# A change to a kernel

A Trainium2 kernel in raw Bass. Each change is traced through the code before it is run; then its result is given, and at the end why.

## The inputs

From the reference program:

~~~python
D_MODEL = 1024
BATCH = 1
SEQ = 512
DEPTH = 1
MLA_HEADS = 8
MLA_NOPE = 64
MLA_ROPE = 32
MLA_V = 64
MLA_Q_LORA = 512
MLA_KV_LORA = 256
DIL_HEADS = 8
DIL_HEAD_DIM = 64
DIL_PATTERNS = ((128, 1), (512, 4), (2048, 16))
DIL_WIDTH = DIL_HEADS * DIL_HEAD_DIM
MIX_WIDTH = MLA_HEADS * MLA_V + DIL_WIDTH
IN_COLS = MLA_Q_LORA + MLA_KV_LORA + MLA_ROPE + 3 * DIL_WIDTH
SPLITS = (MLA_Q_LORA,
          MLA_Q_LORA + MLA_KV_LORA,
          MLA_Q_LORA + MLA_KV_LORA + MLA_ROPE,
          MLA_Q_LORA + MLA_KV_LORA + MLA_ROPE + DIL_WIDTH,
          MLA_Q_LORA + MLA_KV_LORA + MLA_ROPE + 2 * DIL_WIDTH)
D_FF = 2816
CONV_WIDTH = 3
ROPE_THETA = 10000.0
EPS = 1e-6
Q_BLOCK = 128
NEG_INF = -1e30
DEPTH_2 = 2
MIX_WIDTH_2 = D_MODEL
DA_WIDTH = MIX_WIDTH_2 // 2
SC_WIDTH = MIX_WIDTH_2 // 4
LRU_WIDTH = MIX_WIDTH_2 - DA_WIDTH - SC_WIDTH
DA_HEAD_DIM = 64
DA_HEADS = DA_WIDTH // (2 * DA_HEAD_DIM)
NUM_BUCKETS = 32
MAX_DISTANCE = 128
SUBLN_EPS = 1e-5
SC_KERNEL = 3
def setup_inputs(seed=0):
    out = dict(first_inputs(seed))
    for name, value in second_inputs(seed + 1).items():
        if name != "x":
            out[name + "_2"] = value
    return out
def setup_inputs(seed=0):
    import zlib
    import numpy as np
    out = dict(_drawn_inputs(seed))
    spreads = {}
    factors = {'g_mix_norm': 5.883,
     'g_q_lat': 8.0,
     'g_kv_lat': 3.434,
     'g_mla_q_nope': 8.0,
     'g_mla_q_pe': 8.0,
     'g_mla_k_nope': 8.0,
     'g_mla_k_pe': 8.0,
     'g_dil_q': 8.0,
     'g_dil_k': 8.0,
     'b_conv': 4.054,
     'ffn1_norm_2': 4.244,
     'lam_k1_2': 5.199,
     'lam_k2_2': 8.0,
     'subln_gain_2': 20.081,
     'lru_conv_b_2': 113.392,
     'lru_ba_2': 200.0,
     'lru_bx_2': 200.0,
     'ffn2_norm_2': 6.284,
     'final_norm_2': 20.871,
     'lru_wa_2': 28.008,
     'lru_lambda_2': 25.312,
     'lru_conv_w_2': 8.0,
     'lru_wx_2': 8.0}
    for name, (base, spread) in spreads.items():
        noise = np.random.default_rng([zlib.crc32(name.encode()), seed]).standard_normal(out[name].shape)
        drawn = base * np.exp(spread * noise) if base else spread * noise
        out[name] = __import__('jax').numpy.asarray(drawn.astype(out[name].dtype))
    for name, factor in factors.items():
        out[name] = (out[name] * factor).astype(out[name].dtype)
    return out
~~~

## The kernel

This version passes the check below. Parts that the changes do not touch are left out, as marked.

~~~python
from contextlib import ExitStack
import math
import numpy as np
import concourse.bass as bass
from concourse import mybir
from concourse.alu_op_type import AluOpType as ALU
ACT = mybir.ActivationFunctionType
F32 = mybir.dt.float32
F32R = mybir.dt.float32r
I32 = mybir.dt.int32
P = 128
S = 512
D = 1024
DT = D // P
# ... lines 15 to 42 left out
UNIT = {name: n for n, name in enumerate(UNITS)}
# ... lines 44 to 56 left out
AT = {name: v for v, name in enumerate(STREAM)}
# ... lines 58 to 67 left out
STORED = {name: v for v, name in enumerate(stored_order())}
U_ALL = len(STORED)
def column_plan():
    at, n = {}, 0
# ... lines 72 to 74 left out
        at[name] = n
# ... lines 76 to 78 left out
    at, n = {}, 0
# ... lines 80 to 82 left out
        at[name] = n
# ... lines 84 to 87 left out
CONST = {name: n * P for n, name in enumerate(("ident", "ones", "perm64", "permq"))}
# ... lines 89 to 111 left out
    def inc(self, kind, *step, by=1):
        if kind not in self.sems:
            self.sems[kind] = self.ctx.enter_context(self.nc.semaphore("s_" + kind))
        self.count[kind] = self.count.get(kind, 0) + by
        if self.built:
            assert self.value[step] == (kind, self.count[kind]), (kind, step)
        else:
            assert step not in self.value, step
            self.value[step] = (kind, self.count[kind])
        return self.sems[kind], by
    def land(self, kind, *step):
        return self.inc(kind, *step, by=16)
    def at(self, *step):
        if not self.built:
            return None, 0
        kind, v = self.value[step]
        return self.sems[kind], v
# ... lines 129 to 133 left out
def build(nc, wstream, ada_in, x_in, pos_in, cols_in, layer_in, const_in, strip_in, bucket_in, rel_in, lru_in, y_out):
    scratch = nc.dram_tensor("bias_by_distance", (8, 640), F32, kind="Internal").ap()
    strips_dram = nc.dram_tensor("bias_strips", (8, P, S), F32, kind="Internal").ap()
    with ExitStack() as ctx:
        sig = Signals(nc, ctx)
        inc, land, at = sig.inc, sig.land, sig.at
        top = [-(-nc.sbuf_base // 64) * 64]
        def place(name, shape, dt=F32, where=None):
            if where is None:
                where = top[0]
                top[0] += -(-int(np.prod(shape[1:])) * 4 // 32) * 32
                assert top[0] <= nc.sbuf_usable_end, name
            return nc.alloc_sbuf_tensor_at(name, shape, dt, offset=where)
        raw = [place(f"raw{s}", [P, UB, P]) for s in range(2)]
        whi = [place(f"whi{s}", [P, UB, P], F32R) for s in range(2)]
        wlo = [place(f"wlo{s}", [P, UB, P], F32R) for s in range(2)]
        x = place("x", [P, DT, S])
        ahi = place("ahi", [P, DT, S], F32R)
        alo = place("alo", [P, DT, S], F32R)
        big = top[0]
        hhi = place("hhi", [P, FT, S], F32R)
# ... lines 155 to 161 stand in the diff
        mod = place("mod", [P, 48])
        gcol = place("gcol", [P, 16])
        small = place("small", [P, 16])
        own = place("own", [P, 16])
# ... lines 166 to 172 stand in the diff
        stat = [place(f"stat{s}", [P, 16]) for s in range(4)]
        ps = ctx.enter_context(nc.psum_tensor("ps", [P, 8, S], F32))
        early = region("early", 0, [P, ADA_EARLY, UB, P])
        c32 = region("c32", 33.25, [P, DT, 32])
        part = [region(f"part{i}", 42 + 0.5 * i, [P, 2 * P]) for i in range(4)]
        lat_hi, lat_lo = region("lat_hi", 0, [P, 4, S], F32R), region("lat_lo", 4, [P, 4, S], F32R)
        zq, zk = region("zq", 0, [P, 4, S]), region("zk", 4, [P, 4, S])
        kpe = region("kpe", 8, [P, S])
        qn, qp, kn = region("qn", 17, [P, 4, S]), region("qp", 21, [P, 2, S]), region("kn", 4, [P, 4, S])
        qt, kt_ = region("qt", 9, [P, 8, S]), region("kt", 17, [P, 8, S])
        q_turned = region("q_turned", 35.5, [P, 2, S])
        mla_out = [(region(f"mla_hi{i}", 9 + 2 * i, [P, S], F32R), region(f"mla_lo{i}", 10 + 2 * i, [P, S], F32R)) for i in range(4)]
        vt, zv = region("vt", 25, [P, 4, S]), region("zv", 17, [P, 4, S])
        sin_dil, cos_dq, cos_dk = (region(name, 29 + n, [P, S]) for n, name in enumerate(("sin_dil", "cos_dq", "cos_dk")))
        strip_row = region("strip_row", 32, [P, S])
# ... lines 188 to 190 left out
        sin_mla, cos_q, cos_k = (region(name, 37 + n, [P, S]) for n, name in enumerate(("sin_mla", "cos_q", "cos_k")))
# ... lines 192 to 196 left out
        seed_of = {"q": region("seed_q", 40, [P, S]), "kv": rstd, "z": region("seed_z", 21, [P, S])}
        r_of = {"q": region("r_q", 40, [P, S], F32R), "kv": place("r_kv", [P, S], F32R, at_rstd), "z": region("r_z", 21, [P, S], F32R)}
# ... lines 199 to 238 left out
        def C(name, w=P):
            return const[:, CONST[name]:CONST[name] + w]
# ... lines 241 to 244 left out
        def bank(b, m=P, n=S, lo=0):
            return ps[lo:lo + m, b, 0:n]
# ... lines 247 to 291 left out
        def pe_program(pe):
            def mm3(out, s, b, m, rhi, rlo, start, stop, home=None):
                wh, wl = (w[:, b, 0:m] for w in home or (whi[s], wlo[s]))
                pe.matmul(out, wh, rhi, start=start, stop=False)
                pe.matmul(out, wl, rhi, start=False, stop=False)
                return pe.matmul(out, wh, rlo, start=False, stop=stop)
            def unit(u, banks, inputs, parts, order=range(DT), width=P):
                pe.wait_ge(*at("lo", u))
                for kt in order:
                    if inputs:
                        pe.wait_ge(*at(*inputs(kt)))
                    for m in range(2):
                        hi, lo = parts(kt)
                        ins = mm3(bank(banks[m]), u % 2, kt * 2 + m, P, hi, lo, kt == order[0], kt == order[-1], (hi_of(u), lo_of(u)))
                ins.then_inc(*inc("unit", "unit", u))
            def a_parts(kt):
# ... lines 308 to 313 stand in the diff
                pe.matmul(bank(6), C("ones"), rstd[:], start=True, stop=False)
                pe.wait_ge(*at("x_sq", key, DT - 1))
                pe.matmul(bank(6), C("ones"), sq[1][:], start=False, stop=True).then_inc(*inc("total", "total", key))
            def ada_rows(a):
                k = EARLY.index(a)
                pe.wait_ge(*at("early", a))
                if k >= 2:
                    pe.wait_ge(*at("ada_copy", EARLY[k - 2]))
                for kt in range(DT):
                    g = 32 * (kt % 4)
                    ins = pe.matmul(ps[g:g + 32, ROW_BANK[k % 2], 0:2 * P], c32[:, kt, :], early[:, a, 2 * kt:2 * kt + 2, :].rearrange("p b n -> p (b n)"),
                                    start=(kt < 4), stop=(kt >= 4))
                ins.then_inc(*inc("ada_rows", "ada_rows", a))
            def ada_columns(a):
                k = EARLY.index(a)
# ... lines 329 to 334 left out
            def warm(n):
                for _ in range(n):
                    pe.matmul(bank(7), C("ones"), x[:, 0, :], start=True, stop=True)
# ... lines 338 to 345 left out
            def ada_sums(a, b):
                pe.wait_ge(*at("ada_sum", a))
                for m in range(2):
                    ins = pe.transpose(ps[:, b, P * m:P * (m + 1)], acc(a)[:, P * m:P * (m + 1)], C("ident"))
# ... lines 350 to 353 left out
            pe.matmul(bank(1), C("ones")[0:1, :], tmp[1][0:1, :], start=True, stop=True).then_inc(*inc("pos", "pos"))
            ada_rows(4)
            pe.wait_ge(*at("x_added", DT - 1))
            total(3, "x")
# ... lines 358 to 382 left out
            for l in range(LAYERS):
                pe.wait_ge(*at("lam_products", l))
                ins = pe.matmul(ps[:, 1, 2 * l:2 * l + 2], C("ones")[0:64, :], lsmall[l][0:64, 0:2], start=True, stop=True)
# ... lines 386 to 400 left out
            pe.wait_ge(*at("rstd", "x"))
# ... lines 402 to 409 left out
            def product(t):
# ... lines 411 to 434 left out
                for n, (wh, wl, hi, lo) in enumerate(blocks):
# ... lines 436 to 481 left out
            def head_scores(h, *free):
# ... lines 483 to 488 left out
                if h > 0:
                    pe.wait_ge(*at("top", h - 1))
# ... lines 491 to 494 left out
            def pair_scores(p, step):
                if step == 0:
                    pe.wait_ge(*at("head", ("z", p - 4)))
                    pe.wait_ge(*at("head", ("z", p)))
                    pe.wait_ge(*(at("pair_top", p - 1, 1) if p > 4 else at("top", 7)))
# ... lines 500 to 506 left out
            def head_values(h, *free):
# ... lines 508 to 513 left out
                for j in range(4):
                    ins = pe.transpose(ps[:, 4, P * j:P * (j + 1)], src[:, P * j:P * (j + 1)], C("ident"))
                ins.then_inc(*inc("values", "values", h))
            def head_turn(h, banks):
                maps = E[h % 2] if h < 8 else E_pair[h // 2][h % 2]
                pe.wait_ge(*(at("exp", h) if h < 8 else at("norm", h)))
                for b in banks:
# ... lines 521 to 526 left out
                    for j in range(4):
                        if KAT[j][0] == b:
                            for i in range(j, 4):
                                src, to = QAT[i][2] + P * j, KAT[j][1] + P * (i - j)
                                ins = pe.transpose(ps[:, (3, 4, 3)[b], to:to + P], maps[:, src:src + P], C("ident"))
# ... lines 532 to 556 left out
            def pair_features(p):
                pe.wait_ge(*at("otok", p))
                for i in range(4):
                    ins = pe.transpose(ps[:, 5, P * i:P * (i + 1)], otok1[:, P * i:P * (i + 1)], C("ident"))
# ... lines 561 to 575 left out
            for n, t in enumerate(PROJECTED):
# ... lines 577 to 604 left out
            for h in range(8):
                z_half(h + 2, 0, 6, ("moved", ("z", h + 1 if h else 0)) if h < 7 else ("tile", ("z", 8)))
                if h == 0:
                    pe.wait_ge(*at("moved", ("z", 1)))
                    statistics(("z", 0), ("z", 1))
                    scale(("kn", 2), 0, ("top", 0))
# ... lines 611 to 722 left out
                pe.wait_ge(*at("sh_part"))
                pe.wait_ge(*at("x_wo", 5))
                for m in range(2):
                    ins = pe.matmul(ps[:, 4, m:m + 1], sh_part[:, P * m:P * m + P], ONE_32ND, start=True, stop=True)
                ins.then_inc(*inc("sh_mm", "sh_mm"))
            first_gate_unit()
            def feed_forward(f, a_key, before, root):
                for i in range(HALF):
                    g, v = UNIT["gate" + f, i], UNIT["up" + f, i]
                    if f == "c" and i == 1:
                        for m in range(2):
                            pe.wait_ge(*at("first_gate", m))
                    else:
                        for m in range(2):
                            pe.wait_ge(*(at("gate_out", f, i - 1, m) if i else at(*before[m])))
# ... lines 738 to 745 stand in the diff
                    if f == "c" and i in (2, 4, 6, 8):
                        ada_sums(19 + i // 2, 7)
                for c in range(4):
                    banks = (2 * (c % 2), 2 * (c % 2) + 1)
                    for m in range(2):
                        if c >= 2:
                            pe.wait_ge(*at("x_" + f, 2 * (c - 2) + m))
                        else:
                            pe.wait_ge(*at("gate_out" if c == 0 else "up_out", f, HALF - 1, m))
                    for part in range(3):
                        u = UNIT["down" + f, 3 * c + part]
                        n = min(8, FT - 8 * part)
                        pe.wait_ge(*at("lo", u))
                        if u == len(UNITS) - 1:
                            for m in range(2):
# ... lines 761 to 764 left out
                            continue
                        for kt in range(n):
                            t = 8 * part + kt
                            if c == 0:
                                pe.wait_ge(*at("hidden", f, t))
                            for m in range(2):
                                ins = mm3(bank(banks[m]), u % 2, kt * 2 + m, P, hhi[:, t, :], hlo[:, t, :], t == 0, t == FT - 1)
                        ins.then_inc(*inc("unit", "unit", u))
            feed_forward("c", "conv", [("x_wo", 0), ("x_wo", 1), ("x_wo", 2), ("x_wo", 4)], False)
            def layer(l):
                before = "x_c" if l == 0 else "x_20"
                feed_forward(f"1{l}", f"1{l}", [(before, 4 + n) for n in range(4)], True)
                in2 = [UNIT[f"in2{l}", n] for n in IN2_ORDER]
                for c in range(2):
                    for m in range(2):
# ... lines 780 to 787 stand in the diff
                    if n % 4 == 0:
                        pe.wait_ge(*at("lo", u))
                    if n == 0:
                        pe.wait_ge(*at("rstd", f"in2{l}"))
                    if n % 2 == 0 and n >= 4:
                        pe.wait_ge(*at("z2", l, 2 * IN2_ORDER[c - 1] + m))
                    for kt in range(4 * half, 4 * half + 4):
                        ins = mm3(bank(6 + m), u % 2, kt * 2 + m, P, ahi[:, kt, :], alo[:, kt, :], kt == 0, kt == DT - 1)
                    if n % 4 == 3:
                        ins.then_inc(*inc("unit", "unit", u))
                    elif half:
                        ins.then_inc(*inc("tile_mm", "z2_mm", l, 2 * IN2_ORDER[c] + m))
                def scores(h, step):
                    if step == 0:
                        pe.wait_ge(*at("z2", l, h))
# ... lines 803 to 813 left out
                def values(h, *free):
# ... lines 815 to 817 left out
                    for j in range(4):
                        ins = pe.transpose(ps[:, 4, P * j:P * (j + 1)], z2[:, 8 + h, P * j:P * (j + 1)], C("ident"))
                    ins.then_inc(*inc("values", "values2", l, h))
                def turn(h, banks, *free):
                    for step in free:
                        pe.wait_ge(*at(*step))
                    for b in banks:
                        pe.wait_ge(*(at("turned2", l, h, 0) if b == 2 else at("prob2", l, h)))
                        for j in range(4):
                            if KAT[j][0] == b:
                                for i in range(j, 4):
                                    src, to = QAT[i][2] + P * j, KAT[j][1] + P * (i - j)
                                    ins = pe.transpose(ps[:, (3, 4, 3)[b], to:to + P], EE[h % 2][0][:, src:src + P], C("ident"))
# ... lines 831 to 844 left out
                def features(h):
                    pe.wait_ge(*at("otok", l, h))
                    for i in range(4):
                        ins = pe.transpose(ps[:, 5, P * i:P * (i + 1)], otok[:, P * i:P * (i + 1)], C("ident"))
# ... lines 849 to 954 left out
            for l in range(LAYERS):
                layer(l)
            total_last("end", "x_21")
        def act_program(act):
            def split(u):
                act.wait_ge(*at("raw", AT[UNITS[u]]))
                if u == N_UP:
                    act.wait_ge(*at("pair_mix", 7))
                elif u >= 2:
                    act.wait_ge(*at("unit", u - 2))
                act.activation(hi_of(u)[:], raw[AT[UNITS[u]] % 2][:], ACT.Copy).then_inc(*inc("hi", "hi", u))
            def root(b, key):
                if key != "x":
                    act.preload_act_table_set(LOG_EXP)
                act.wait_ge(*at("total", key))
# ... lines 970 to 975 stand in the diff
                    act.wait_ge(*at(name, j))
                    if gain:
                        if j == 0 and banks_done:
                            act.wait_ge(*at(*banks_done))
                        act.activation(ahi[:, j, :], x[:, j, :], ACT.Copy, scale=gain(j)).then_inc(*inc("a_hi", "a_hi", sum_key, j))
                for m in range(2):
                    j = j0 + m
                    act.wait_ge(*at(name, j))
                    act.wait_ge(*(at("added", sum_key, j - 2) if j >= 2 else at("clear", sum_key)))
                    act.activation(sq[m][:], x[:, j, :], ACT.Square).then_inc(*inc("x_sq", "x_sq", sum_key, j))
            def unscaled(j):
                act.wait_ge(*at("x_wo", j))
                act.wait_ge(*at("gain", 1))
                if j == 4:
                    act.wait_ge(*at("unit", N_WO + 3))
                act.activation(ahi[:, j, :], x[:, j, :], ACT.Copy, scale=gcol[:, 8 + j:9 + j]).then_inc(*inc("a_hi", "a_hi", "conv0", j))
            def modulated(key, g, sh):
                for j in range(DT):
                    if j == 6:
                        act.wait_ge(*at("sh_mm"))
                        act.activation(FIRST_SHIFT, ps[:, 4, 0:2], ACT.Copy).then_inc(*inc("first_shift", "first_shift"))
# ... lines 997 to 1015 left out
            def own_gain(n, i):
                name, lo, w = (("g_q", 0, 64), ("g_q", 64, 32), ("g_k", 0, 64), ("freq_mla", 64, 32))[n]
                return act.activation(gains[w * i:w * i + w, n:n + 1], col(name)[lo:lo + w], ACT.Copy)
# ... lines 1019 to 1025 left out
            def ada_copy(a):
                k = EARLY.index(a)
                act.wait_ge(*at("ada_rows", a))
                act.activation(part[k % 4][:], ps[:, ROW_BANK[k % 2], 0:2 * P], ACT.Copy).then_inc(*inc("ada_copy", "ada_copy", a))
# ... lines 1030 to 1034 left out
            def split_half(u, e):
                act.wait_ge(*at("raw", AT[UNITS[u]]))
                w = slice(8 * e, 8 * e + 8)
                act.activation(whi[u % 2][:, w, :], raw[AT[UNITS[u]] % 2][:, w, :], ACT.Copy).then_inc(*inc("hi", *(("hi", u) if e else ("hi_half", u))))
# ... lines 1039 to 1085 left out
            for name, by, gain in (("k", "permq", "g_k"),):
                act.activation(turn_by[name][:], C(by), ACT.Copy, scale=col(gain))
            act.wait_ge(*at("own_clear"))
            act.activation(tmp[3][:, 0:64].rearrange("p (g n) -> p g n", g=4), C("ident").rearrange("p (g n) -> p g n", g=4)[:, :, 16:32], ACT.Copy, scale=-1.0,
                           accum_out=LOW_ROW).then_inc(*inc("low_row", "low_row"))
            act.wait_ge(*at("turn_clear"))
            for i in range(4):
                ins = act.activation(turn_by["q"][32 * i:32 * i + 32, 32 * i:32 * i + 32], C("permq")[64:96, 64:96], ACT.Copy, scale=col("g_q")[64:96])
            ins.then_inc(*inc("turn_by", "turn_by"))
            def latent(kind, j, b, hi, gain, u=None):
                if u is not None:
                    act.wait_ge(*at("unit", u))
                act.activation(hi[:, j, :], bank(b), ACT.Copy, scale=col(gain, j)).then_inc(*inc("lat_hi", "lat_hi", kind, j))
# ... lines 1099 to 1104 left out
            for n, (cos, sin) in enumerate(((cos_dq, sin_dil), (cos_q, sin_mla))):
# ... lines 1106 to 1113 left out
            def split_queries(g):
# ... lines 1115 to 1117 left out
                for n, (a, b, lo, w) in enumerate(QUERY_PARTS):
                    act.activation(by_tile(whi[u % 2])[:, :, a:b].rearrange("p k (h d) -> p k h d", h=4),
                                   of_queries(raw[AT["qb", g] % 2], lo, w), ACT.Copy).then_inc(*inc("hi", *(("hi", u) if n else ("hi_q", u))))
# ... lines 1121 to 1131 left out
            def projected(t):
                b = projected_bank(t)
                act.wait_ge(*(at("unit", UNIT_ENDS[t]) if t in UNIT_ENDS else at("tile_mm", t)))
                if t[0] == "v":
                    act.activation(vt[:, t[1], :], bank(b), ACT.Copy).then_inc(*inc("tile", "tile", t))
                else:
                    tile, rows, _, _, _ = source(t)
                    act.activation(tile, bank(b, rows), ACT.Copy)
                    squares(t, rows, b)
            def z_read(j, b):
                u = UNIT["z", 6 + j - j % 2]
                act.wait_ge(*(at("unit", u) if j % 2 else at("z_mm", j)))
                if j < 8:
                    act.activation((zq if j < 4 else zk)[:, j % 4, :], bank(b), ACT.Copy)
                    squares(("z", j), P, b)
                else:
                    act.activation(zv[:, j - 8, :], bank(b), ACT.Copy).then_inc(*inc("tile", "tile", ("z", j)))
            def z_move(j, b):
# ... lines 1150 to 1153 left out
                for r in range(4):
                    w, to = slice(32 * r, 32 * r + 32), 32 * (r ^ 1)
                    ins = act.activation(tmp[n % 2][to:to + 32, :], ps[w, b, :], ACT.Copy, scale=TURN_GAIN[w, j // 4:j // 4 + 1])
# ... lines 1157 to 1168 left out
            def split_kv():
                act.wait_ge(*at("raw", AT["kvb", 0]))
                act.wait_ge(*at("unit", N_KVB - 2))
                for kt in range(2):
                    for e in range(2):
                        act.activation(by_heads(whi[N_KVB % 2])[:, kt, e, :].rearrange("p (h d) -> p h d", h=8),
                                       of_heads(raw[AT["kvb", 0] % 2])[:, kt, :, e, :], ACT.Copy).then_inc(*inc("hi", *(("hi", N_KVB) if kt and e else ("hi_kv", kt, e))))
# ... lines 1176 to 1190 left out
            def head_exp(h):
                act.wait_ge(*at("top", h))
# ... lines 1193 to 1197 left out
            def head_values(h):
# ... lines 1199 to 1201 left out
                if h == 0:
                    act.wait_ge(*at("scale", "rms"))
                    act.activation(TOKEN_RMS, ps[:, 3, 0:4], ACT.Copy).then_inc(*inc("token_rms", "token_rms"))
                    act.wait_ge(*at("token_rms"))
                if h < 8:
                    for j in range(4):
                        ins = act.activation(vtok[:, j, :], ps[:, 4, P * j:P * (j + 1)], ACT.Copy, scale=TOKEN_RMS[:, j:j + 1])
                    ins.then_inc(*inc("vtok", "vtok", h))
                    return
                act.activation(vtok[:], ps[:, 4, :].rearrange("p (j d) -> p j d", j=4), ACT.Copy).then_inc(*inc("vtok", "vtok", h))
            def head_turned(h, banks=(0, 1, 2)):
# ... lines 1213 to 1219 left out
                for b in banks:
                    w, to = (256 if b == 2 else 512), 512 * b
                    act.wait_ge(*at("turn", h, b))
                    act.activation(out[:, to:to + w], ps[:, (3, 4, 3)[b], 0:w], ACT.Copy).then_inc(*inc("turned", "turned", h, b))
# ... lines 1224 to 1231 left out
            def pair_out(p):
                act.wait_ge(*(at("pair_features", p) if p < 4 else at("pair_mix", p)))
                act.activation(mla_out[p][0][:] if p < 4 else ahi[:, p, :], bank(5), ACT.Copy).then_inc(*inc("out_hi", "out_hi", p))
# ... lines 1235 to 1294 left out
            act.activation(sh_part[:], ps[:, 5, 0:2 * P], ACT.Copy).then_inc(*inc("sh_part", "sh_part"))
            modulated("conv", 8, 24)
            def convolved(f, i, m, off):
                j = 2 * i + m + off * FT
                b = 2 * off + m
                if i == 0 and off == 0:
                    act.wait_ge(*at("first_shift"))
                    act.wait_ge(*at("first_gate", m))
                    act.activation(first_gate[m][:], first_gate[m][:], ACT.Identity, bias=FIRST_SHIFT[:, m:m + 1]).then_inc(*inc("shifted", "shifted", m))
                    act.wait_ge(*at("shifted", m))
                elif m == 0:
                    act.wait_ge(*at("unit", UNIT[("up" if off else "gate") + f, i]))
                if i > 0:
                    act.wait_ge(*(at("product", f, i - 1, m) if off else at("hidden", f, 2 * i - 2 + m)))
                elif off == 0:
                    act.wait_ge(*at("a", "conv", DT - 2 + m))
                act.activation(tmp[b][:], first_gate[m][:] if i == 0 and off == 0 else bank(b), ACT.Identity, bias=col("b_conv", j), scale=col("w_conv2", j))\
                    .then_inc(*inc("conv_1", "conv_1", f, i, off, m))
# ... lines 1313 to 1318 stand in the diff
                        root(6, root_key)
                    if f == "c":
                        for m in range(2):
                            convolved(f, i, m, 0)
                    if i == 0:
                        act.preload_act_table(ACT.Silu)
                    for m in range(2):
                        act.wait_ge(*at("gate_out", f, i, m))
                        act.activation(tmp[m][:], tmp[m][:], ACT.Silu).then_inc(*inc("silu", "silu", f, i, m))
                    split(v + 2)
                    if f == "c":
                        for m in range(2):
                            convolved(f, i, m, 1)
                    for m in range(2):
                        act.wait_ge(*at("product" if f == "c" else "up_out", f, i, m))
                        act.activation(hhi[:, 2 * i + m, :], tmp[m][:], ACT.Copy).then_inc(*inc("h_hi", "h_hi", f, 2 * i + m))
                for c in range(4):
                    for part in range(3):
                        u = UNIT["down" + f, 3 * c + part]
                        if u + 2 < len(UNITS):
                            split(u + 2)
                    residual("x_" + f, gain, sum_key, None, 2 * c)
            feed_forward("c", "10", lambda j: ffn_gain("c", j))
# ... lines 1342 to 1347 stand in the diff
                split(k + 3)
                def exp(h, step):
                    act.wait_ge(*at("top2", l, h, step))
                    for m in range(2):
                        st, e = stat[2 * (h % 2) + m], EE[h % 2][m]
                        for i in TWO_ROWS[step][0]:
                            w = slice(QAT[i][2], QAT[i][2] + P * (i + 1))
                            ins = act.activation(e[:, w], e[:, w], ACT.Exp, bias=st[:, 4 + i:5 + i], accum_out=st[:, 8 + i:9 + i])
                    ins.then_inc(*inc("exp", "exp2", l, h, step))
                def values(h):
                    act.wait_ge(*at("values2", l, h))
                    if h > 0:
                        act.wait_ge(*at("mix2", l, h - 1))
                    act.activation(vtok2[:], ps[:, 4, :].rearrange("p (j d) -> p j d", j=4), ACT.Copy).then_inc(*inc("vtok", "vtok2", l, h))
                def turned(h, banks=(0, 1, 2)):
                    if h > 0 and 0 in banks:
                        act.wait_ge(*at("mix2", l, h - 1))
                    for b in banks:
                        w, to = (256 if b == 2 else 512), 512 * b
                        act.wait_ge(*at("turn2", l, h, b))
                        act.activation(PT2[:, to:to + w], ps[:, (3, 4, 3)[b], 0:w], ACT.Copy).then_inc(*inc("turned", "turned2", l, h, b))
# ... lines 1369 to 1380 left out
                def head_out(h):
                    act.wait_ge(*at("features", l, h))
                    act.activation(mixed_parts(h)[0], bank(5), ACT.Copy, scale=lsmall[l][:, 6:7]).then_inc(*inc("mixed_hi", "mixed_hi", l, h))
                def split_mixed(n):
                    act.wait_ge(*at("mixed", l, n))
                    act.activation(mixed_parts(n)[0], z2[:, MIXED_AT[n], :], ACT.Copy).then_inc(*inc("mixed_hi", "mixed_hi", l, n))
# ... lines 1387 to 1408 left out
                def conv_in(f):
                    act.wait_ge(*at("conv_p", l, f))
                    act.activation(z2[:, 16 + f, :], z2[:, 18 + f, :], ACT.Copy, scale=lcol(l, "sc_w", 4 + f)).then_inc(*inc("sc_1", "sc_1", l, f))
# ... lines 1412 to 1483 left out
        def dve_program(dve):
            def split(u):
                dve.wait_ge(*at("hi", u))
                r = AT[UNITS[u]] % 2
                dve.tensor_tensor(lo_of(u)[:], raw[r][:], hi_of(u)[:].bitcast(F32), ALU.subtract).then_inc(*inc("lo_dve", "lo", u))
            def root(key):
                dve.wait_ge(*at("total_read", key))
                if key == "x":
                    dve.tensor_scalar(sq[0][:], bank(3), -0.5 / D, -0.5e-6, ALU.mult, ALU.add).then_inc(*inc("rstd", "mean", key))
                    dve.tensor_tensor(sq[1][:], rstd[:], rstd[:], ALU.mult).then_inc(*inc("rstd", "seed_2", key))
                    dve.wait_ge(*at("seed_2", key))
                    dve.tensor_tensor(sq[1][:], sq[1][:], sq[0][:], ALU.mult).then_inc(*inc("rstd", "seed_m", key))
                    dve.wait_ge(*at("seed_m", key))
                    dve.scalar_tensor_tensor(rstd[:], sq[1][:], 1.5, rstd[:], ALU.add, ALU.mult).then_inc(*inc("rstd", "rstd", key))
                    return
                if key not in ("wo", "end"):
                    dve.wait_ge(*at("added", key, DT - 1))
                dve.tensor_tensor(sq[1][:], rstd[:], rstd[:], ALU.mult).then_inc(*inc("rstd", "seed_2", key))
                dve.wait_ge(*at("seed_2", key))
# ... lines 1503 to 1508 stand in the diff
                dve.wait_ge(*at("x_sq", key, j))
                dve.wait_ge(*(at("added", key, j - 1) if j else at("clear", key)))
                dve.tensor_tensor(rstd[:], rstd[:], sq[j % 2][:], ALU.add).then_inc(*inc("added", "added", key, j))
            def residual(step, name, scale, gain, sum_key, j0):
                dve.wait_ge(*at(*step))
                if sum_key == "end" and j0 == DT - 2:
                    j = DT - 2
                    dve.scalar_tensor_tensor(x[:, j, :], bank(2), scale(j), x[:, j, :], ALU.mult, ALU.add).then_inc(*inc("x", name, j))
                    add_square("end", j)
                    dve.wait_ge(*at("unit", len(UNITS) - 1))
                    dve.scalar_tensor_tensor(x[:, j + 1, :], bank(3), scale(j + 1), x[:, j + 1, :], ALU.mult, ALU.add)\
                        .then_inc(*inc("x", name, j + 1))
                    return
                for m in range(2):
                    dve.scalar_tensor_tensor(x[:, j0 + m, :], bank(2 * (j0 // 2 % 2) + m), scale(j0 + m), x[:, j0 + m, :], ALU.mult, ALU.add)\
                        .then_inc(*inc("x", name, j0 + m))
                if gain:
                    for m in range(2):
                        j = j0 + m
                        dve.wait_ge(*at("a_hi", sum_key, j))
                        dve.scalar_tensor_tensor(alo[:, j, :], x[:, j, :], gain(j), ahi[:, j, :].bitcast(F32), ALU.mult, ALU.subtract)\
# ... lines 1530 to 1532 left out
            def modulated(key, root_key, n_gain, g, sh):
                dve.wait_ge(*at("rstd", root_key))
                dve.wait_ge(*at("gain", n_gain))
                for j in range(DT + 1):
                    if j < DT:
                        if j >= 4:
                            dve.wait_ge(*at("a", key, j - 4))
                        dve.scalar_tensor_tensor(tmp[j % 4][:], x[:, j, :], gcol[:, g + j:g + j + 1], rstd[:], ALU.mult, ALU.mult)\
                            .then_inc(*inc("scaled", "scaled", key, j))
                    if j > 0:
                        n = j - 1
                        dve.wait_ge(*at("a_hi", key, n))
                        dve.scalar_tensor_tensor(alo[:, n, :], tmp[n % 4][:], mod[:, sh + n:sh + n + 1], ahi[:, n, :].bitcast(F32),
                                                 ALU.add, ALU.subtract).then_inc(*inc("a", "a", key, n))
# ... lines 1547 to 1585 left out
            def first_scaled(j):
                dve.wait_ge(*at("gain0", j // 2))
                dve.wait_ge(*(at("a", "first", j - 4) if j >= 4 else at("rstd", "x")))
                dve.scalar_tensor_tensor(tmp[j % 4][:], x[:, j, :], gcol[:, j:j + 1], rstd[:], ALU.mult, ALU.mult)\
                    .then_inc(*inc("scaled", "scaled", "first", j))
            def first_low(j):
                dve.wait_ge(*at("a_hi", "first", j))
                dve.scalar_tensor_tensor(alo[:, j, :], tmp[j % 4][:], mod[:, j:j + 1], ahi[:, j, :].bitcast(F32), ALU.add, ALU.subtract)\
                    .then_inc(*inc("a", "a", "first", j))
            def x_added(j):
                dve.wait_ge(*at("x_sq", "x", j))
                if j == 1:
                    dve.tensor_tensor(rstd[:], SQUARES[0][:], SQUARES[1][:], ALU.add).then_inc(*inc("x_added", "x_added", j))
                else:
                    dve.wait_ge(*at("x_added", j - 1))
                    dve.tensor_tensor(rstd[:], rstd[:], SQUARES[j % 4][:], ALU.add).then_inc(*inc("x_added", "x_added", j))
            def split_half(u, e):
                dve.wait_ge(*at(*(("hi", u) if e else ("hi_half", u))))
                w = slice(8 * e, 8 * e + 8)
                dve.tensor_tensor(wlo[u % 2][:, w, :], raw[AT[UNITS[u]] % 2][:, w, :], whi[u % 2][:, w, :].bitcast(F32), ALU.subtract)\
# ... lines 1606 to 1614 left out
            for n, f in enumerate((col("freq_dil"), gains[:, 3:4])):
# ... lines 1616 to 1665 left out
            def latent(kind, j, b, hi, lo, gain):
                dve.wait_ge(*at("lat_sq", kind, j))
                dve.scalar_tensor_tensor(lo[:, j, :], bank(b), col(gain, j), hi[:, j, :].bitcast(F32), ALU.mult, ALU.subtract)\
                    .then_inc(*inc("lat_lo", "lat_lo", kind, j))
            def angle(n):
# ... lines 1671 to 1677 left out
                for i, c in enumerate((C1, C2, C3)):
# ... lines 1679 to 1689 left out
            for n, (cos, other, g, g_other) in enumerate(((cos_dq, cos_dk, col("g_dq"), col("g_dk")), (cos_q, cos_k, gains[:, 1:2], col("g_k")))):
# ... lines 1691 to 1694 left out
            def split_queries(g):
                u = N_QB + g
                for n, (a, b, lo, w) in enumerate(QUERY_PARTS):
                    hi, low = (by_tile(v[u % 2])[:, :, a:b].rearrange("p k (h d) -> p k h d", h=4) for v in (whi, wlo))
                    dve.wait_ge(*(at("hi", u) if n else at("hi_q", u)))
                    dve.tensor_tensor(low, of_queries(raw[AT["qb", g] % 2], lo, w), hi.bitcast(F32), ALU.subtract)\
# ... lines 1701 to 1704 left out
            for l in range(LAYERS):
# ... lines 1706 to 1722 left out
                dve.tensor_tensor(a[:, 12:14], a[:, 12:14], a[:, 18:20], ALU.subtract).then_inc(*inc("decay", "decay_t3", l))
# ... lines 1724 to 1726 left out
                dve.tensor_tensor(a[:, 4:5], a[:, 2:3], a[:, 3:4], ALU.subtract).then_inc(*inc("decay", "lam_d", l))
# ... lines 1728 to 1779 left out
            for kt in range(2):
                for e in range(2):
                    hi, lo = (by_heads(w[N_KVB % 2])[:, kt, e, :].rearrange("p (h d) -> p h d", h=8) for w in (whi, wlo))
                    dve.tensor_tensor(lo, of_heads(raw[AT["kvb", 0] % 2])[:, kt, :, e, :], hi.bitcast(F32), ALU.subtract)\
# ... lines 1784 to 1801 left out
            def head_top(h):
# ... lines 1803 to 1818 left out
                dve.tensor_scalar(st[:, 4:8], st[:, 0:4], -1.0, None, ALU.mult).then_inc(*inc("top", "top", h))
            def pair_top(p, step):
# ... lines 1821 to 1837 left out
                ins.then_inc(*inc("top", "pair_top", p, step))
# ... lines 1839 to 1859 left out
            def pair_out(p):
                hi, lo = mla_out[p] if p < 4 else (ahi[:, p, :], alo[:, p, :])
                dve.wait_ge(*at("out_hi", p))
                dve.tensor_tensor(lo[:] if p < 4 else lo, bank(5), (hi[:] if p < 4 else hi).bitcast(F32), ALU.subtract).then_inc(*inc("out_lo", "out_lo", p))
# ... lines 1864 to 1936 left out
            def unscaled(j):
                dve.wait_ge(*at("a_hi", "conv0", j))
                dve.scalar_tensor_tensor(alo[:, j, :], x[:, j, :], gcol[:, 8 + j:9 + j], ahi[:, j, :].bitcast(F32), ALU.mult, ALU.subtract)\
# ... lines 1940 to 1955 left out
            for j in range(4, DT - 1):
                x_wo(9 + j)
                add_square("wo", j)
            for j in range(4, DT):
                unscaled(j)
            root("wo")
            modulated("conv", "wo", 1, 8, 24)
            def convolve(f, i, off):
                for d, w in ((1, "w_conv1"), (2, "w_conv0")):
                    for m in range(2):
                        j, b = 2 * i + m + off * FT, 2 * off + m
                        dve.wait_ge(*(at("conv_1", f, i, off, m) if d == 1 else at("conv_2", f, i, off, m)))
                        dve.scalar_tensor_tensor(tmp[b][:, d:], first_gate[m][:, 0:S - d] if i == 0 and off == 0 else bank(b, n=S - d), col(w, j), tmp[b][:, d:], ALU.mult, ALU.add)\
                            .then_inc(*(inc("conv", "conv_2", f, i, off, m) if d == 1 else
                                        inc("conv", "up_out" if off else "gate_out", f, i, m)))
# ... lines 1971 to 1976 stand in the diff
                        if i == 0:
                            dve.wait_ge(*at("unit", g))
                            for m in range(2):
                                dve.tensor_tensor(first_gate[m][:], bank(m), rstd[:], ALU.mult).then_inc(*inc("first_gate", "first_gate", m))
                        split(g + 2)
                        convolve(f, i, 0)
                        split(v + 2)
                        convolve(f, i, 1)
                        for m in range(2):
                            dve.wait_ge(*at("silu", f, i, m))
                            dve.wait_ge(*at("up_out", f, i, m))
                            dve.tensor_tensor(tmp[m][:], tmp[m][:], tmp[2 + m][:], ALU.mult).then_inc(*inc("product", "product", f, i, m))
                        if i in (2, 4, 6, 8):
                            ada_total(19 + i // 2, 7)
                    else:
                        if i == 0:
                            if root_key:
                                root(root_key)
                        split(g + 2)
                        dve.wait_ge(*at("unit", g))
                        if i == 0:
                            dve.wait_ge(*at("rstd", root_key))
                        for m in range(2):
                            if i > 0:
                                dve.wait_ge(*at("hidden", f, 2 * i - 2 + m))
                            dve.tensor_tensor(tmp[m][:], bank(m), rstd[:], ALU.mult).then_inc(*inc("gate_out", "gate_out", f, i, m))
# ... lines 2003 to 2008 left out
                    for m in range(2):
# ... lines 2010 to 2012 left out
                        dve.tensor_tensor(hlo[:, 2 * i + m, :], tmp[m][:], hhi[:, 2 * i + m, :].bitcast(F32), ALU.subtract)\
# ... lines 2014 to 2025 left out
            def layer(l):
                feed_forward(f"1{l}", f"in2{l}", f"1{l}")
                k = UNIT[f"in2{l}", IN2_ORDER[0]]
                def z_out(t):
# ... lines 2030 to 2034 left out
                    dve.tensor_tensor(z2[:, t, :], bank(2 * n + m if n < 2 else 6 + m), rstd[:], ALU.mult).then_inc(*inc("z2", "z2", l, t))
                def top(h, step):
# ... lines 2037 to 2054 left out
                    ins.then_inc(*inc("top", "top2", l, h, step))
# ... lines 2056 to 2089 left out
                def head_out(h):
                    hi, lo = mixed_parts(h)
                    dve.wait_ge(*at("mixed_hi", l, h))
                    dve.scalar_tensor_tensor(lo, bank(5), lsmall[l][:, 6:7], hi.bitcast(F32), ALU.mult, ALU.subtract)\
                        .then_inc(*inc("mixed_lo", "mixed_lo", l, h))
                def split_mixed(n):
                    hi, lo = mixed_parts(n)
                    dve.wait_ge(*at("mixed_hi", l, n))
                    dve.tensor_tensor(lo, z2[:, MIXED_AT[n], :], hi.bitcast(F32), ALU.subtract).then_inc(*inc("mixed_lo", "mixed_lo", l, n))
# ... lines 2099 to 2120 left out
                def conv_out(f):
                    dve.wait_ge(*at("sc_1", l, f))
                    for d in range(1, 3):
                        if d > 1:
                            dve.wait_ge(*at("sc_tap", l, f, d - 1))
                        dve.scalar_tensor_tensor(z2[:, 16 + f, d:], z2[:, 18 + f, 0:S - d], lcol(l, "sc_w", 2 * (2 - d) + f), z2[:, 16 + f, d:],
                                                 ALU.mult, ALU.add)\
                            .then_inc(*inc("sc_tap", "sc_tap", l, f, d))
                    dve.wait_ge(*at("sc_tap", l, f, 2))
                    dve.tensor_tensor(z2[:, 14 + f, :], z2[:, 16 + f, :], z2[:, 14 + f, :], ALU.mult).then_inc(*inc("mixed", "mixed", l, 4 + f))
                def gated(f):
                    dve.wait_ge(*at("gelu", l, f))
                    dve.wait_ge(*at("scan", l, f))
                    dve.tensor_tensor(z2[:, 12 + f, :], tmp[2][:], z2[:, 12 + f, :], ALU.mult).then_inc(*inc("mixed", "mixed", l, 6 + f))
                def x_part(c):
# ... lines 2136 to 2141 stand in the diff
                z_out(0)
                z_out(1)
                z_out(4)
                z_out(5)
                split(k + 3)
                top(0, 0)
                z_out(8)
                top(0, 1)
                z_out(9)
                split(k + 4)
                prob(0)
                z_out(2)
                top(1, 0)
                z_out(3)
                split(k + 5)
# ... lines 2157 to 2159 left out
                top(1, 1)
# ... lines 2161 to 2166 left out
                top(2, 0)
# ... lines 2168 to 2172 left out
                top(2, 1)
# ... lines 2174 to 2179 left out
                top(3, 0)
# ... lines 2181 to 2185 left out
                top(3, 1)
# ... lines 2187 to 2228 left out
            dve.wait_ge(*at("rstd", "end"))
            for j in range(DT):
                dve.wait_ge(*at("x_sq", "end", j))
                dve.scalar_tensor_tensor(x[:, j, :], x[:, j, :], col("final", j), rstd[:], ALU.mult, ALU.mult).then_inc(*inc("y", "y", j))
        def pool_program(pool):
# ... lines 2234 to 2262 left out
            by_quarter = C("ident").rearrange("p (g n) -> p g n", g=4)
            pool.tensor_tensor(own[:, 3:4], C("ident")[:, 2:3], C("ident")[:, 3:4], ALU.add).then_inc(*inc("constants", "own_a"))
            pool.tensor_tensor(own[:, 7:8], C("ident")[:, 18:19], C("ident")[:, 19:20], ALU.add).then_inc(*inc("constants", "own_b"))
# ... lines 2266 to 2269 left out
            pool.tensor_tensor(sel[:, ROW_ONE + 24:ROW_ONE + 25], C("ident")[:, 70:71], C("ident")[:, 86:87], ALU.add).then_inc(*inc("constants", "row_one"))
# ... lines 2271 to 2304 left out
            for n, w in enumerate((slice(0, 2), slice(2, 8))):
# ... lines 2306 to 2310 left out
            pool.wait_ge(*at("top", 7))
# ... lines 2312 to 2315 left out
            def feed_forward(f):
                if f == "c":
                    return
                for i in range(HALF):
                    for m in range(2):
                        pool.wait_ge(*at("silu", f, i, m))
                        pool.tensor_tensor(tmp[m][:], tmp[m][:], rstd[:], ALU.mult).then_inc(*inc("silu_r", "silu_r", f, i, m))
# ... lines 2323 to 2388 left out
def blocks_of(w, order):
    out = np.zeros((len(order), P, P), w.dtype)
    for n, b in enumerate(order):
# ... lines 2392 to 2450 left out
def constants():
    ident = np.eye(P)
    ones = np.ones((P, P))
    blk64 = np.kron(np.eye(2), np.ones((64, 64)) / 64)
# ... lines 2455 to 2465 left out
    const = np.concatenate([ident, ones, blk64, blkq, perm64, permq], 1).astype(np.float32)
# ... lines 2467 to 2481 left out
def kernel(**inputs):
# ... lines 2483 to 2498 left out
    for l in range(LAYERS):
        lam = np.zeros((4, P), np.float32)
        for n, name in enumerate(("lam_q1_2", "lam_k1_2", "lam_q2_2", "lam_k2_2")):
# ... lines 2502 to 2509 left out
        for n, name in enumerate(("lru_wa_2", "lru_wx_2")):
# ... lines 2511 to 2535 left out
~~~

## The check

Each version is built for the chip and then run in the instruction-level simulator with its race detector on. The run must end, and the outputs must be finite and agree with the reference within bounds. A version can fail by a data race, a semaphore race, a deadlock, NaN or inf, wrong values, a read of memory that it has not written, or a refusal by the build. The simulator fills memory that was never written with NaN and refuses most reads of bytes that still belong to an earlier tile.

## Change 1, to the kernel above

~~~diff
--- before.py
+++ after.py
@@ -155,7 +155,9 @@
         hlo = place("hlo", [P, FT, S], F32R)
         def region(name, tile, shape, dt=F32):
             return place(name, shape, dt, big + int(tile * TILE))
+        at_ones = top[0] + CONST["ones"] * 4
         const = place("const", [P, len(CONST) * P])
+        ones_r = place("ones_r", [P, P], F32R, at_ones)
         cols = place("cols", [P, NCOL])
         lc = [place(f"lc{l}", [P, NLCOL]) for l in range(LAYERS)]
         bd = [place(f"bd{l}", [P, 4, P]) for l in range(LAYERS)]
@@ -166,7 +168,9 @@
         sel = place("sel", [P, 250])
         gains = place("gains", [P, 4])
         lsmall = [place(f"lsmall{l}", [P, 32]) for l in range(LAYERS)]
+        at_sq = top[0]
         sq = [place(f"sq{s}", [P, S]) for s in range(2)]
+        sum_hi, sum_lo = (place(name, [P, S], F32R, at_sq + n * S * 4) for n, name in enumerate(("sum_hi", "sum_lo")))
         tmp = [place(f"tmp{s}", [P, S]) for s in range(4)]
         at_rstd = top[0]
         rstd = place("rstd", [P, S])
@@ -308,6 +312,10 @@
                 return ahi[:, kt, :], alo[:, kt, :]
             def total(b, key):
                 pe.matmul(bank(b), C("ones"), rstd[:], start=True, stop=True).then_inc(*inc("total", "total", key))
+            def total_halves(b, key):
+                pe.wait_ge(*at("sum_lo", key))
+                pe.matmul(bank(b), ones_r[:], sum_hi[:], start=True, stop=False)
+                pe.matmul(bank(b), ones_r[:], sum_lo[:], start=False, stop=True).then_inc(*inc("total", "total", key))
             def total_last(key, last):
                 pe.wait_ge(*at("added", key, DT - 2))
                 pe.wait_ge(*at(last, 3))
@@ -738,8 +746,7 @@
                     if f != "c" or i > 0:
                         unit(g, (0, 1), (lambda kt: ("a", a_key, kt)) if i == 0 else None, a_parts)
                     if i == 0 and root:
-                        pe.wait_ge(*at("added", a_key, DT - 1))
-                        total(6, a_key)
+                        total_halves(6, a_key)
                     for m in range(2):
                         pe.wait_ge(*(at("up_out", f, i - 1, m) if i else at(*before[2 + m])))
                     unit(v, (2, 3), (lambda kt: ("a", a_key, kt)) if f == "c" and i == 0 else None, a_parts)
@@ -780,8 +787,7 @@
                         pe.wait_ge(*at(f"x_1{l}", 4 + 2 * c + m))
                     unit(in2[c], (2 * c, 2 * c + 1), (lambda kt: ("a", f"in2{l}", kt)) if c == 0 else None, a_parts)
                     if c == 0:
-                        pe.wait_ge(*at("added", f"in2{l}", DT - 1))
-                        total(6, f"in2{l}")
+                        total_halves(6, f"in2{l}")
                 def quarter(n):
                     c, m, half = 2 + n // 4, n // 2 % 2, n % 2
                     u = in2[c]
@@ -970,6 +976,9 @@
                 act.activation(rstd[:], bank(b), ACT.Ln, bias=EPS if key == "x" else 0.0, scale=1.0 / D).then_inc(*inc("total_read", "mean_log", key))
                 act.wait_ge(*at("mean_log", key))
                 act.activation(rstd[:], rstd[:], ACT.Exp, scale=-0.5).then_inc(*inc("total_read", "total_read", key))
+            def halves(key):
+                act.wait_ge(*at("added", key, DT - 1))
+                act.activation(sum_hi[:], rstd[:], ACT.Copy).then_inc(*inc("sum_hi", "sum_hi", key))
             def residual(name, gain, sum_key, banks_done, j0=0):
                 for m in range(2 if gain else 0):
                     j = j0 + m
@@ -1313,6 +1322,8 @@
             def feed_forward(f, sum_key, gain, root_key=None):
                 for i in range(HALF):
                     g, v = UNIT["gate" + f, i], UNIT["up" + f, i]
+                    if i == 0 and root_key:
+                        halves(root_key)
                     if f != "c" or i > 0:
                         split(g + 2)
                     if i == 0 and root_key:
@@ -1342,6 +1353,7 @@
             def layer(l):
                 feed_forward(f"1{l}", f"in2{l}", lambda j: ffn_gain(f"1{l}", j), f"1{l}")
                 k = UNIT[f"in2{l}", IN2_ORDER[0]]
+                halves(f"in2{l}")
                 split(k + 2)
                 root(6, f"in2{l}")
                 act.preload_act_table_set(LOG_EXP)
@@ -1503,6 +1515,9 @@
                 dve.scalar_tensor_tensor(sq[1][:], bank(6), -0.5 / D, sq[1][:], ALU.mult, ALU.mult).then_inc(*inc("rstd", "seed_m", key))
                 dve.wait_ge(*at("seed_m", key))
                 dve.scalar_tensor_tensor(rstd[:], sq[1][:], 1.5, rstd[:], ALU.add, ALU.mult).then_inc(*inc("rstd", "rstd", key))
+            def halves(key):
+                dve.wait_ge(*at("sum_hi", key))
+                dve.tensor_tensor(sum_lo[:], rstd[:], sum_hi[:].bitcast(F32), ALU.subtract).then_inc(*inc("sum_lo", "sum_lo", key))
             def clear(key):
                 dve.memset(rstd[:], D * 1e-6 / P).then_inc(*inc("clear", "clear", key))
             def add_square(key, j):
@@ -1971,6 +1986,8 @@
             def feed_forward(f, sum_key, root_key=None):
                 for i in range(HALF):
                     g, v = UNIT["gate" + f, i], UNIT["up" + f, i]
+                    if i == 0 and root_key:
+                        halves(root_key)
                     if f == "c":
                         if i in (2, 4, 6, 8):
                             ada_acc(19 + i // 2)
@@ -2136,6 +2153,7 @@
                     u = UNIT[f"wout{l}", c // 4]
                     dve.wait_ge(*(at("unit", u) if c % 4 == 3 else at("out_part", l, c)))
                     dve.tensor_tensor(x[:, c, :], bank(OUT_BANK[c]), x[:, c, :], ALU.add).then_inc(*inc("x_part", "x_part2", l, c))
+                halves(f"in2{l}")
                 split(k + 2)
                 root(f"in2{l}")
                 dve.wait_ge(*at("rstd", f"in2{l}"))
~~~

### Trace

1. Hunks in order.
- Placement: `ones_r`, [P, P] F32R, at `at_ones = top[0] + CONST["ones"] * 4`, over the ones block of `const`.
- `sum_hi`, `sum_lo`, [P, S] F32R, over `sq[0]` and `sq[1]`.
- PE: `total_halves(b, key)`, a wait on `sum_lo` and two F32R matmuls into bank 6, incrementing `total`.
- PE call sites: feed-forward with `root`, and `in2{l}`; the `added` wait and `total(6, ...)` go.
- ACT: `halves(key)` reads `rstd`, writes `sum_hi`, semaphore `sum_hi`; called before `split(g + 2)` at i = 0 and before `split(k + 2)`.
- DVE: `halves(key)` reads `rstd` and `sum_hi`, writes `sum_lo`, semaphore `sum_lo`; called at the matching places.

2. Addresses. `CONST` gives ident 0, ones 128, perm64 256, permq 384, in elements. `at_ones` is taken before `const` is placed, so it is the start of `const` plus 512 bytes. That is the first byte of `C("ones")`, and P * 4 = 512 bytes end where perm64 begins. `at_sq` is the start of `sq[0]`; each `sq` takes 512 * 4 = 2048 bytes, a multiple of 32, and `sum_lo` is at `at_sq + 2048`, the start of `sq[1]`. The `where` branch of `place` does not advance `top`, so no space is added.

3. Does ACT overwrite `sq[0]` while the last squares are still being added? ACT waits `at("added", key, DT - 1)`. `add_square` chains `added` from j = 0 to 7 with `dve.wait_ge(*(at("added", key, j - 1) if j else at("clear", key)))`. At step 7 both the read of `sq[0]` at j = 6 and that of `sq[1]` at j = 7 are complete, and `rstd` is final. The `added` wait closes this for both halves, since DVE writes `sum_lo` after `sum_hi`.

4. Can `rstd` change under `halves`? Its next writer is ACT's `Ln` in `root`, after `act.wait_ge(*at("total", key))`. The `total` increment follows `pe.wait_ge(*at("sum_lo", key))`, and `sum_lo` completes only after DVE has read `rstd`. ACT's own read completes before `sum_hi` reaches its value, which DVE awaited. Ordered.

5. Can `sum_hi` or `sum_lo` be overwritten before the matmuls read them? DVE's `root` writes `sq[1]` after `total_read`, which comes after `mean_log` and `total`. The increment is on the second matmul, and the Trainium skill's tensor engine page says MATMULs start and complete in program order, so the first has also read `sum_hi`. The next residual `Square` into `sq[0]` waits `clear` of its key, and ACT has already passed `total` on its own queue. No race on the printed lines.

6. Bank 6. The sum goes to the same bank as before, at the same place in the PE program. The first matmul has `start=True` and the second `start=False, stop=True`, with no other matmul between, so one group sums both halves. Bank 6 is read by ACT after `total` and by DVE after `total_read`. Some of the earlier readers of bank 6 are in lines left out; the write is not moved earlier in the PE queue, but the printed lines alone do not re-prove that wait.

7. Deadlock, layer 0, key "10". DVE runs `halves`, then `root`, then `split(g + 2)`. ACT runs `halves`, `split(g + 2)`, `root`. PE runs `unit(g)`, `total_halves`, `unit(v)`.
- ACT `halves` needs `added`, from DVE residual work that precedes DVE `halves`; that work needs `x_sq`, which ACT issued earlier.
- DVE `halves` needs `sum_hi`, which ACT issues before it blocks on `unit(g)`.
- PE `unit(g)` needs weights already split and the `a` tiles, all earlier on DVE; then it needs `sum_lo`, already issued.
- ACT `root` then gets `total`, and DVE `root` gets `total_read`.
There is no cycle.

8. For `in2{l}`: ACT `halves`, `split(k + 2)`, `root`; DVE `halves`, `split(k + 2)`, `root`; PE `unit(in2[0])` then `total_halves`. ACT's split waits for the earlier unit, which does not need `total`. DVE's split waits `hi`, issued before ACT's `root`. No cycle. For the second feed-forward of each layer the call lines are left out; `halves` is keyed on the same `root_key` as `root`.

9. Semaphores. `sum_hi` is incremented by ACT only and `sum_lo` by DVE only, in queue order, so each value has one meaning. The `assert step not in self.value` is met because each key occurs once on each engine. `total` still rises once per key, on PE.

10. Values. ACT writes `sum_hi` rounded to F32R, and DVE subtracts `sum_hi[:].bitcast(F32)` into the F32R `sum_lo`, the form used for `whi` and `wlo`. Ones are exact in any rounded form, so hi plus lo keeps far more than single-pass precision. The values are sound.

11. Operand legality. The `sum_hi` writer is an ACT output in F32R and the `sum_lo` writer a DVE output in F32R, both under their own names. Who writes `ones_r`? No line in the diff does. Its bytes come in as part of `const`, an F32 tensor, filled from `const_in`. The new stationary operand is therefore an F32R tensor that has no writer under its own name and whose bytes were never rounded by an instruction with F32R output.

12. Do other F32R operands share that state? `whi` and `wlo` are written as F32R by ACT and DVE; `hhi`, `hlo`, `ahi` and `alo` likewise. `r_kv` lies over `rstd`, but its writer is in left-out lines. Thus `ones_r` is the only printed F32R matmul operand without an F32R producer. By address, the bytes are initialised: earlier matmuls such as `total(3, "x")` use `C("ones")`, so PE has already passed the const load. A NaN or unordered read is therefore excluded.

13. Weighing. Apart from the left-out readers of bank 6 and the left-out call lines, ordering, deadlock, semaphores and arithmetic close on printed lines. What also stays open is whether the builder accepts an F32R matmul operand whose producer is an F32 load under another name. The Trainium skill does not say. A builder that demands rounded producers for F32R matmuls would refuse at build, before any run. If the check follows declared tensors and tolerates a name with no writer, the version passes, with step 5's `sq` alias as the riskiest access, closed by the `total` wait. The two are near even; the unrounded, unwritten `ones_r` tips the forecast slightly to a refusal.

Verdict before the run: the build refuses it (chance of passing: 48 in 100).

### Result

The version read memory that it had not written, or went out of bounds.

~~~text
RuntimeError: Attempt to read data for sbuf tensor ones_r_61 (id: 18) accessed memory that's potentially conflicting with
  - const_60 (line 146, 
~~~

## Trying a fix

The message, cut after "line 146,", says that a read of `ones_r_61` met bytes that conflict with `const_60`. Change 1 places `ones_r` at `at_ones`, 512 bytes into `const`, and `total_halves` reads `ones_r[:]`, but no instruction writes that tensor. Step 11 noticed the missing writer; step 12 wrongly let the `const` load stand in for it, since the simulator keeps those bytes as `const`. `sum_hi` and `sum_lo` also lie over other tensors, but each is written under its own name first. A repair has to write `ones_r` before the matmuls without taking the ones from `const`, which `total_last` still needs. `tmp[1]` holds nothing live between the residual and the root, needs no new space, and DVE can fill it in `halves` before `sum_lo`.

~~~diff
--- before.py
+++ after.py
@@ -156,7 +156,5 @@
         def region(name, tile, shape, dt=F32):
             return place(name, shape, dt, big + int(tile * TILE))
-        at_ones = top[0] + CONST["ones"] * 4
         const = place("const", [P, len(CONST) * P])
-        ones_r = place("ones_r", [P, P], F32R, at_ones)
         cols = place("cols", [P, NCOL])
         lc = [place(f"lc{l}", [P, NLCOL]) for l in range(LAYERS)]
@@ -172,5 +170,7 @@
         sq = [place(f"sq{s}", [P, S]) for s in range(2)]
         sum_hi, sum_lo = (place(name, [P, S], F32R, at_sq + n * S * 4) for n, name in enumerate(("sum_hi", "sum_lo")))
+        at_tmp = top[0]
         tmp = [place(f"tmp{s}", [P, S]) for s in range(4)]
+        ones_r = place("ones_r", [P, P], F32R, at_tmp + S * 4)
         at_rstd = top[0]
         rstd = place("rstd", [P, S])
@@ -1518,4 +1518,5 @@
             def halves(key):
                 dve.wait_ge(*at("sum_hi", key))
+                dve.tensor_copy(ones_r[:], C("ones")).then_inc(*inc("sum_lo", "ones_r", key))
                 dve.tensor_tensor(sum_lo[:], rstd[:], sum_hi[:].bitcast(F32), ALU.subtract).then_inc(*inc("sum_lo", "sum_lo", key))
             def clear(key):
~~~

DVE now writes `ones_r` as F32R before the increment that PE awaits, and `const` stays whole. The `sum_lo` semaphore rises twice per key on one engine, and the awaited value counts both. The next printed write of `tmp[1]`, `gate_out`, follows DVE's `root` and so `total`. The space total does not grow. The risks are a left-out use of `tmp[1]` in the mixing part that does not wait for `total`, and a fault the first read hid. A pass is likely. Chance of passing: 80 in 100.

The patched version passed the check.

The run confirms that a write through `ones_r` before the matmuls cures the fault, and no second fault showed; the patched version was not run on a chip. That `tmp[1]` is free around the `in2{l}` keys, and before the second feed-forward of each layer, rests in part on left-out lines, and the run found no conflict there. The patch adds a DVE copy for each key ahead of `sum_lo`, and takes no order away.

## Why change 1 failed

The rule that decides the case is the check's own: it refuses most reads of bytes that still belong to an earlier tile, and that ownership passes with a write through the new name, not with an address. Before the change the ones were read as `C("ones")`, a slice of `const` itself, so name and owner agreed.

On a chip those addresses held 1.0, and earlier matmuls had used `C("ones")`, so stale data is not the fault. Whether a chip reads an unrounded 1.0 as F32R correctly is not run.

The trace in hindsight. Step 12 stopped short at two statements that hold as far as they go: "By address, the bytes are initialised" and "A NaN or unordered read is therefore excluded". Step 11 already held the deciding fact, "an F32R tensor that has no writer under its own name", and step 13 sent it mainly to the build as a matter of rounding. The build accepted the operand; the refusal came on reading.

Step 13 also named the `sq` alias as the riskiest access if the version passed; the refused read was of `ones_r`, and the patched version passes with the `sq` alias unchanged. The possible F32R refusal at build was not borne out. The patched version gives `ones_r` an F32R writer, so it does not test whether the unrounded operand alone would have passed.

To carry over. When a change places a new tensor name over another tensor's bytes, find an instruction that writes those bytes through the new name before its first read; for most reads, bytes initialised under the old name do not satisfy this check.
